# A change to a kernel

A Trainium2 kernel in raw Bass. Each change is traced through the code before it is run; then its result is given, and at the end why.

## The inputs

From the reference program:

~~~python
D_MODEL = 1024
BATCH = 1
SEQ = 256
DEPTH = 2
GRID_W = 64
CTX_LEN = 256
N_MIXERS = 4
HEAD_DIM = 64
ROPE_THETA = 10000.0
NA_HEADS = 16
NA_WIN_H = 8
NA_WIN_W = 16
GQA_HEADS = 16
GQA_KV_HEADS = 4
SWA_HEADS = 16
SWA_KV_HEADS = 2
SWA_WINDOW = 128
Q_BLOCK = 128
LRU_WIDTH = D_MODEL
LRU_BLOCKS = 16
LRU_BLOCK_DIM = LRU_WIDTH // LRU_BLOCKS
CONV_WIDTH = 4
LRU_C = 8.0
FFN_HIDDEN = ((8 * D_MODEL + 2) // 3 + 255) // 256 * 256
N_MOD = 6
EPS = 1e-6
MASK_VALUE = -1e30
N_NA_LAYERS = (DEPTH + 3) // N_MIXERS
N_GQA_LAYERS = (DEPTH + 2) // N_MIXERS
N_SWA_LAYERS = (DEPTH + 1) // N_MIXERS
N_LRU_LAYERS = DEPTH // N_MIXERS
CONV_WIDTH_2 = 3
A_HEADS = 8
A_HEAD_DIM = 64
A_WIDTH = A_HEADS * A_HEAD_DIM
POOL_WINDOWS = (2, 4, 8, 16)
B_GROUPS = len(POOL_WINDOWS)
B_GROUP_DIM = 128
B_WIDTH = B_GROUPS * B_GROUP_DIM
EVEN_IN = 3 * A_WIDTH + B_WIDTH
EVEN_MIX = A_WIDTH + B_WIDTH
CHUNK = 128
C_HEADS = 8
C_HEAD_DIM = 128
C_WIDTH = C_HEADS * C_HEAD_DIM
D_FF = 2816
def setup_inputs(seed=0):
    out = dict(first_inputs(seed))
    for name, value in second_inputs(seed + 1).items():
        if name != "x":
            out[name + "_2"] = value
    return out
def setup_inputs(seed=0):
    import zlib
    import numpy as np
    out = dict(_drawn_inputs(seed))
    spreads = {}
    factors = {'norm_mix': 8.0,
     'norm_ffn': 4.414,
     'na_rpb': 8.0,
     'gqa_q_gain': 8.0,
     'gqa_k_gain': 8.0,
     'sgu_norm_2': 3.973,
     'b_spatial_2': 2.812,
     'b_conv_ffn_2': 5.037}
    for name, (base, spread) in spreads.items():
        noise = np.random.default_rng([zlib.crc32(name.encode()), seed]).standard_normal(out[name].shape)
        drawn = base * np.exp(spread * noise) if base else spread * noise
        out[name] = __import__('jax').numpy.asarray(drawn.astype(out[name].dtype))
    for name, factor in factors.items():
        out[name] = (out[name] * factor).astype(out[name].dtype)
    return out
~~~

## The kernel

This version passes the check below. Parts that the changes do not touch are left out, as marked.

~~~python
from collections import namedtuple
from contextlib import ExitStack
import numpy as np
import concourse.bass as bass
from concourse import mybir
F32 = mybir.dt.float32
F32R = mybir.dt.float32r
ALU = mybir.AluOpType
ACT = mybir.ActivationFunctionType
AX = mybir.AxisListType
P = 128
D = 1024
KT = D // P
T = 256
# ... lines 15 to 22 left out
C_ID, C_ONE, C_EPS, C_BD, C_ROT, C_COS, C_SIN, C_CNT = 0, 128, 129, 130, 258, 386, 642, 898
NCONST = 962
V_ADAB, V_C, V_NMIX, V_NFFN, V_NFIN = 0, 96, 112, 128, 144
# ... lines 26 to 51 left out
    return c
class Engine:
    def __init__(self, e):
        self.e, self.past = e, {}
    def wait_ge(self, sem, value):
        if value > self.past.get(id(sem), 0):
            self.past[id(sem)] = value
            self.e.wait_ge(sem, value)
def semaphores(nc, stage, names):
# ... lines 61 to 69 stand in the diff
    with ExitStack() as ctx:
        pe, act, dve, pool, sp = (Engine(e) for e in (nc.tensor, nc.scalar, nc.vector, nc.gpsimd, nc.sync))
        def sb(name, shape, dt=F32):
            return ctx.enter_context(nc.sbuf_tensor(name, shape, dt))
        cst = sb("cst", [P, NCONST])
        vt = sb("vt", [P, 384])
        mod = sb("mod", [P, 2, 48, 2])
        coef = sb("coef", [P, 2, 2, 2, 8])
        four = sb("four", [P, 32])
# ... lines 79 to 93 left out
        def at(kib, name, shape, dt=F32):
            n = int(np.prod(shape[1:])) * 4
            assert kib * 1024 + n <= arena_size, (name, kib, n)
            return nc.alloc_sbuf_tensor_at(name, shape, dt, offset=arena + int(kib * 1024))
        psum = ctx.enter_context(nc.psum_tensor("psum", [P, 8, 512], F32))
        bank = [psum[:, i, :] for i in range(8)]
        stat = bank[7]
        qT = at(0, "qT0", [P, KT, TT])
        kT = at(16, "kT0", [P, KT, TT])
        vtok = at(32, "vtok0", [P, 4, D])
        bias_t = at(48, "bias", [P, 2, 2, 6, 64])
        xh0, xl0 = at(62, "xh0", [P, KT, TT], F32R), at(78, "xl0", [P, KT, TT], F32R)
        vrow = at(48, "vrow", [P, 3, P])
# ... lines 107 to 113 stand in the diff
        qh2, ql2 = at(0, "qh2", [P, KT, T], F32R), at(8, "ql2", [P, KT, T], F32R)
        kh2, kl2 = at(16, "kh2", [P, 4, TT], F32R), at(24, "kl2", [P, 4, TT], F32R)
        v2, rb1 = at(32, "v2", [P, 4, 256]), at(36, "rb1", [P, 2, T])
# ... lines 117 to 123 stand in the diff
        mixh, mixl = at(16, "mixh", [P, KT, T], F32R), at(24, "mixl", [P, KT, T], F32R)
        tmp = at(32, "ptmp", [P, 2, T])
        ws, wsT = at(46, "ws", [P, 8, P]), at(50, "wsT", [P, 8, P])
        bsp, sgn = at(54, "bsp", [1, D]), at(58, "sgn", [P, D])
        bsh, bsl, one_r = at(70, "bsh", [1, 4, 2, P], F32R), at(54, "bsl", [1, 4, 2, P], F32R), at(44, "one_r", [1, P], F32R)
        v = at(62, "v", [P, 2, D])
        mixh1, mixl1 = at(0, "mixh1", [P, KT, T], F32R), at(8, "mixl1", [P, KT, T], F32R)
        x5, a1 = at(78, "x5", [P, KT, 2, T], F32R), at(0, "a1", [P, FT, 2, T], F32R)
        xh5, xl5 = (x5[:, :, s, :] for s in range(2))
# ... lines 133 to 135 left out
        sums0 = sb("sums0", [P, 3, 32, 2])
        ident = cst[:, C_ID:C_ID + P]
# ... lines 138 to 150 left out
        def twice(ap):
            return ap[:, 0:T].unsqueeze(1).to_broadcast([P, 2, T])
# ... lines 153 to 157 left out
        def stage(name, chunks):
            steps = [(name, i) for i in range(len(chunks))]
            for step, src in zip(steps, chunks):
                where[step] = len(weights)
                weights.append(src)
            return steps
        def up_chunks(wa, wg, ca, cg, groups):
            return [c for i in groups for c in (cols(wa, ca + 256 * i), cols(wg, cg + 256 * i))]
# ... lines 166 to 168 left out
        THIRDS = [(0, 4), (4, 8), (8, 11)]
# ... lines 170 to 204 left out
        after = {i: [8 + i] for i in range(11)}
        after[10] = [18, 19]
# ... lines 207 to 219 left out
        W = semaphores(nc, "w", "hi lo used")
        def view(t, slot, src):
            _, nk, n = src
# ... lines 223 to 226 left out
        def sync_program():
# ... lines 228 to 233 left out
            for p, (kind, x) in enumerate(dma):
# ... lines 235 to 238 left out
                elif (kind, x) == ("w", 8):
                    sp.wait_ge(C.turned, 2)
                    load_bias(0)
                    load_bias(1)
                elif (kind, x) == ("w", first_o0 + 5):
                    for g in range(2, 8):
                        sp.wait_ge(A0.step, 2 * (g - 1))
                        load_bias(g)
                    sp.wait_ge(A0.pv, 16)
                    sp.wait_ge(A0.scaled, 16)
# ... lines 249 to 255 left out
                elif (kind, x) == ("w", first_o1 + 5):
                    sp.wait_ge(A1.s, base1.s + 16)
# ... lines 258 to 262 left out
                if p >= NRAW:
# ... lines 264 to 266 left out
                    else:
                        sp.wait_ge(W.hi, before + 1)
                        sp.wait_ge(W.lo, before + 1)
# ... lines 270 to 275 left out
        def split_hi(c):
# ... lines 277 to 282 left out
            act.e.activation(wh[:, c % NSPL, 0:z], raw[:, p % NRAW, 0:z], ACT.Copy).then_inc(W.hi, 1)
        def split_lo(c):
# ... lines 285 to 287 left out
            dve.wait_ge(W.hi, c + 1)
            dve.e.tensor_tensor(wl[:, c % NSPL, 0:z], raw[:, p % NRAW, 0:z], wh[:, c % NSPL, 0:z].bitcast(F32),
                                ALU.subtract).then_inc(W.lo, 1)
        def split_for(split, c):
            split(c + AHEAD)
        def taken(c):
            pe.wait_ge(W.lo, c + 1)
            return view(wh, c % NSPL, weights[c]), view(wl, c % NSPL, weights[c])
        def mm(o, l, r, start, stop, shared=False):
            return pe.e.matmul(o, l, r, start=start, stop=stop, skip_group_check=shared)
# ... lines 298 to 406 left out
        N = semaphores(nc, "norm", "stat root recip spread scaled xh xl coef copy")
# ... lines 408 to 412 left out
        def root_act(n, cols_):
            act.wait_ge(N.stat, n + 1)
            act.wait_ge(N.spread, n)
            act.e.activation(small[:, 24:24 + cols_], stat[:, 0:cols_], ACT.Sqrt, scale=1.0 / D, bias=epsc).then_inc(N.root, 1)
        def recip_dve(n, cols_):
            dve.wait_ge(N.root, n + 1)
            dve.e.reciprocal(small[:, 24:24 + cols_], small[:, 24:24 + cols_]).then_inc(N.recip, 1)
        def spread_pe(n, cols_):
            pe.wait_ge(N.recip, n + 1)
# ... lines 422 to 451 left out
        def coefs_dve(l, which):
            j = 1 if which == 0 else 4
            base = (V_NMIX if which == 0 else V_NFFN) + 8 * l
# ... lines 455 to 462 left out
        C = semaphores(nc, "c", "turned vt act dve")
# ... lines 464 to 486 left out
        def setup_pe():
            pe.wait_ge(L.cst, 16)
            pe.wait_ge(L.row0, 64)
            pe.e.transpose(bank[6][:, 0:P], vrow[:, 0, :], ident).then_inc(C.turned, 1)
# ... lines 491 to 504 left out
        def setup_act():
# ... lines 506 to 518 left out
            act.e.activation(small[:, 24:28], small[:, 16:20], ACT.Sqrt, scale=1.0 / D, bias=epsc).then_inc(N.root, 1)
# ... lines 520 to 547 left out
        def setup_dve():
            dve.e.memset(rstd[:, :], 0.0).then_inc(C.dve, 1)
            dve.wait_ge(L.cst, 16)
            dve.e.tensor_reduce(four[:, :], ident.rearrange("p (j r) -> p r j", j=4), AX.X, ALU.add).then_inc(C.dve, 1)
            dve.wait_ge(C.turned, 1)
# ... lines 553 to 602 left out
        B = semaphores(nc, "bias", "in0 in1 masked hi lo")
# ... lines 604 to 609 left out
        def bias_pool(g):
# ... lines 611 to 613 left out
            for half in range(2):
                b = bias_t[64 * half:64 * half + 64, s, :, :, :].rearrange("p a b c -> p (a b) c")
                lo, hi = b[:, :, 16:64], b[:, :, 0:48]
                pool.e.affine_select(out=lo, in_=lo, compare_op=ALU.is_ge, fill=MASK, base=55, pattern=[[0, 12], [-1, 48]],
                                     channel_multiplier=-1).then_inc(B.masked, 1)
                pool.wait_ge(B.masked, 4 * g + 2 * half + 1)
                pool.e.affine_select(out=hi, in_=hi, compare_op=ALU.is_ge, fill=MASK, base=-56, pattern=[[0, 12], [1, 48]],
# ... lines 621 to 623 left out
        def qkv0_first_pe():
# ... lines 625 to 652 left out
            for g in range(2):
                last = pe.e.transpose(bank[6][:, g * P:(g + 1) * P], vrow[:, g + 1, :], ident)
            last.then_inc(C.turned, 1)
# ... lines 656 to 693 left out
        def qkv0_act():
            for step in st_qkv0:
# ... lines 696 to 701 left out
                if i < 4:
                    act.wait_ge(W.used, c + 1)
                    for m in range(2):
                        act.e.activation(qT[:, 2 * i + m, :], b[m][:, :], ACT.Copy, scale=0.125).then_inc(Q0.act, 1)
# ... lines 706 to 710 left out
        def rest_dve():
            dve.wait_ge(C.turned, 2)
# ... lines 713 to 730 left out
                        dve.e.tensor_copy(kT[:, 2 * (i - 4) + m, :], b[m][:, :]).then_inc(Q0.dve, 1)
                    continue
                if i % 2:
                    for t in range(2, 4):
                        to, o = v0_tile((i - 8) // 2, t, c, dve)
                        dve.e.tensor_copy(to, o).then_inc(Q0.dve, 1)
        ATT = "s max exp recip turned copied_a copied_d spread pv scaled o_hi o_lo step"
        Steps = namedtuple("Steps", "first second before pv")
# ... lines 739 to 756 stand in the diff
                    for h in range(2):
                        done = mm(o[64 * h:64 * h + 64, 0:T], values(g, c, h), A_.pt[:, g % 2, h, c, :], c == 0, c == nc_ - 1)
                if last:
                    done.then_inc(S.pv, 1)
            def values_pe(i, before):
                for g in range(len(A_.groups)):
                    first, second = A_.steps.first[g] == i, A_.steps.second[g] == i
                    if first and not before or second and A_.steps.before[g] == before:
                        values_part(g, first, second)
            for i in range(A_.last):
                if i < n:
                    if i >= 2:
                        pe.wait_ge(S.exp, b_.exp + 2 * (i - 1))
# ... lines 770 to 774 left out
                if 0 <= j < n:
                    pe.wait_ge(S.exp, b_.exp + 2 * j + 2)
                    if j:
                        pe.wait_ge(S.copied_a, b_.copied_a + j)
                        pe.wait_ge(S.copied_d, b_.copied_d + j)
                    elif turn:
                        turn()
                    parts = A_.units[j][1]
                    for h in range(2):
                        for c in range(4 // parts):
                            for x in range(parts):
                                w = 4 // parts * x + c
                                last = pe.e.transpose(bank[4 + h][:, (parts * c + x) * P:(parts * c + x + 1) * P],
                                                      scr[:, 2 * (j % 3) + h, w * P:w * P + P], ident)
                    last.then_inc(S.turned, 1)
                values_pe(i, False)
        def turned(A_, j, h):
            g, parts, x, _ = A_.units[j]
            if parts == 2:
                return A_.pt[:, g % 2, h, 0:2, :].rearrange("p c q -> p (c q)"), bank[4 + h][:, :]
            return A_.pt[:, g % 2, h, :, x * P:x * P + P], bank[4 + h][:, :].rearrange("p (c q) -> p c q", q=P)
        def attention_act(A_):
            S, b_, n = A_.S, A_.base, A_.n
            for i in range(A_.last):
                j = i - 1
                if 0 <= j < n:
                    _, parts, _, at_ = A_.units[j]
                    nk = TT // parts
                    for h in range(2):
                        act.wait_ge(S.max, b_.max + 2 * j + h + 1)
                        if j >= 3:
                            act.wait_ge(S.turned, b_.turned + j - 2)
                        for x in range(parts):
                            w = slice(x * nk, x * nk + nk)
                            last = act.e.activation(scr[:, 2 * (j % 3) + h, w], bank[2 * (j % 2) + h][:, w], ACT.Exp,
                                                    bias=A_.sums[:, 0, at_ + x, h:h + 1], scale=A_.scale(j, h),
                                                    accum_out=A_.sums[:, 1, at_ + x, h:h + 1])
                        last.then_inc(S.exp, 1)
                j = i - 2
                if 0 <= j < n:
                    g = A_.units[j][0]
                    act.wait_ge(S.turned, b_.turned + j + 1)
                    if g >= 2:
                        act.wait_ge(S.pv, b_.pv + g - 1)
                    to, o = turned(A_, j, 0)
                    act.e.activation(to, o, ACT.Copy).then_inc(S.copied_a, 1)
                for g, pv in enumerate(A_.steps.pv):
                    if i == pv + 1:
                        act.wait_ge(S.pv, b_.pv + g + 1)
                        if g >= 2:
                            act.wait_ge(S.scaled, b_.scaled + g - 1)
                        act.e.activation(A_.rb[:, g % 2, :], bank[6 + g % 2][:, T:TT], ACT.Copy).then_inc(S.spread, 1)
                    elif i == pv + 2:
                        act.wait_ge(S.scaled, b_.scaled + g + 1)
                        act.e.activation(A_.hi(g), turned_o(g), ACT.Copy).then_inc(S.o_hi, 1)
        def attention_dve(A_, first, prep=None):
            S, b_, n = A_.S, A_.base, A_.n
            for i in range(A_.last):
                if i < n:
                    _, parts, _, at_ = A_.units[i]
                    dve.wait_ge(S.s, b_.s + i + 1)
                    first(i)
                    for h in range(2):
                        b = bank[2 * (i % 2) + h][:, :]
                        dve.e.tensor_reduce(A_.sums[:, 0, at_:at_ + parts, h], b if parts == 1 else two(b), AX.X, ALU.max,
                                            negate=True).then_inc(S.max if A_.rms is None else S.step, 1)
                    if A_.rms is not None:
                        m = A_.sums[:, 0, i, :]
                        dve.wait_ge(S.step, b_.step + 2 * i + 2)
# ... lines 844 to 857 stand in the diff
                    if i == pv + 1:
                        dve.wait_ge(S.pv, b_.pv + g + 1)
                        if g >= 2:
                            dve.wait_ge(S.o_hi, b_.o_hi + g - 1)
                        dve.wait_ge(S.spread, b_.spread + g + 1)
                        dve.e.tensor_tensor(turned_o(g), bank[6 + g % 2][:, 0:T], A_.rb[:, g % 2, :], ALU.mult).then_inc(S.scaled, 1)
                    elif i == pv + 2:
                        dve.wait_ge(S.scaled, b_.scaled + g + 1)
                        dve.wait_ge(S.o_hi, b_.o_hi + g + 1)
                        dve.e.tensor_tensor(A_.lo(g), turned_o(g), A_.hi(g).bitcast(F32), ALU.subtract).then_inc(S.o_lo, 1)
        def turned_o(g):
            return acc[:, g % 2 * T:g % 2 * T + T]
# ... lines 870 to 881 stand in the diff
            for qt in ((2, 3), (0,), (1,))[kind]:
                w = slice(qt * P, qt * P + P)
                for h in range(2):
                    r = slice(64 * h, 64 * h + 64)
                    if kind:
                        last = mm(b[h][:, :], qT[r, p, w], kT[r, p, :], True, True)
                    else:
                        last = mm(b[h][:, (qt - 2) * T:(qt - 1) * T], qT[r, p, w], kT[r, p, T:TT], True, True)
            last.then_inc(A0.s, 1)
# ... lines 891 to 893 left out
        def biased0(i):
            p, qt = i // 3, i % 3 - 1
            if qt >= 0:
                b = psum[:, 2 * (i % 2):2 * (i % 2) + 2, 0:T].rearrange("p h (r c) -> p h r c", c=64)
                dve.wait_ge(B.masked, 4 * p + 4)
                dve.e.tensor_tensor(b, b, bias_t[:, p % 2, :, 2 - 2 * qt:6 - 2 * qt, ::-1], ALU.add).then_inc(A0.step, 1)
                dve.wait_ge(A0.step, 2 * p + qt + 1)
        def attention0_pe():
# ... lines 902 to 911 left out
            attention_pe(C0, score0, values0, fill, turn, value)
        def attention0_act():
            attention_act(C0)
        def attention0_dve():
            attention_dve(C0, biased0, lambda i: ada_copy(LATE) if i == 1 else None)
# ... lines 917 to 920 left out
        def o0_pe():
            ada_fold(LATE)
            pe.wait_ge(A0.exp, 48)
            pe.wait_ge(A0.copied_a, 24)
            pe.wait_ge(A0.copied_d, 24)
            for step in st_o0:
# ... lines 927 to 930 left out
                group_T([x[:, :] for x in b], [where[step]], xh1, xl1, TT, lambda k: pe.wait_ge(A0.o_lo, 2 * k + 2), k_outer=i == 0)
# ... lines 932 to 947 left out
        def residual_dve(i, b, l, j, base):
            for m in range(2):
                for s in range(2):
                    k, w = 2 * i + m, slice(s * T, s * T + T)
                    dve.wait_ge(O0.res, base + 4 * i + 2 * m + s - 15)
# ... lines 953 to 975 left out
        G0 = semaphores(nc, "ffn0", "tanh g1 g2 hi lo copy1 sum1 copy2 sum2")
# ... lines 977 to 987 left out
        def ffn0_banks_pe(step):
            g, b, _ = groups0[step]
# ... lines 990 to 992 left out
        def ffn0_pe():
            for third, (up, dn) in enumerate(st_ffn0):
                base = 2 * THIRDS[third][0]
                for step in up + dn:
# ... lines 997 to 999 left out
                    else:
                        group_T(ffn0_banks_pe(step), [c], ah0, al0, TT, lambda k: pe.wait_ge(G0.lo, base + k + 1), k_outer=step[1] == 0)
# ... lines 1002 to 1006 left out
        def ffn0_act():
            for k in range(KT):
                normed_act(1, TT, 0, 1, xh2, k)
            for third, (up, dn) in enumerate(st_ffn0):
                p0 = THIRDS[third][0]
                for step in up:
# ... lines 1013 to 1019 left out
                    for m in range(2):
                        if p >= 3:
                            act.wait_ge(G0.lo, 2 * (p - 3) + m + 1)
                        act.e.activation(scr[:, (2 * p + m) % 6, :], a[m][:, :], ACT.Tanh, scale=0.5).then_inc(G0.tanh, 1)
                    for m in range(2):
                        act.wait_ge(G0.g2, 2 * p + m + 1)
                        act.e.activation(ah0[:, 2 * i + m, :], scr[:, (2 * p + m) % 6, :], ACT.Copy).then_inc(G0.hi, 1)
# ... lines 1027 to 1039 left out
        def ffn0_dve():
# ... lines 1041 to 1045 left out
            for third, (up, dn) in enumerate(st_ffn0):
                p0 = THIRDS[third][0]
                for step in up:
# ... lines 1049 to 1063 left out
                    for m in range(2):
                        dve.wait_ge(G0.hi, 2 * p + m + 1)
                        dve.e.tensor_tensor(al0[:, 2 * i + m, :], scr[:, (2 * p + m) % 6, :], ah0[:, 2 * i + m, :].bitcast(F32),
                                            ALU.subtract).then_inc(G0.lo, 1)
# ... lines 1068 to 1079 left out
        K1 = semaphores(nc, "k1", "square copy stat root wide spread rot cos sum ctx")
        R1 = semaphores(nc, "q1", "square copy stat rot cos sum root recip")
# ... lines 1082 to 1095 left out
        def qkv1_pe():
            group_T([x[:, :] for x in kbank], [c_qkv1[0]], xh3, xl3, TT, lambda k: pe.wait_ge(N.xl, 32 + 2 * k + 2), k_outer=True)
            def query_pe(i):
# ... lines 1099 to 1107 left out
                mm(aux[u][:, :], rot, slot(q_cp[i]), True, True).then_inc(R1.rot, 1)
            for i in range(4):
# ... lines 1110 to 1121 left out
                elif i == 1:
                    for m in range(2):
                        pe.wait_ge(K1.wide, 2 * m + 2)
# ... lines 1125 to 1127 left out
                elif i == 2:
                    for m in range(2):
                        aux_free(AUX_KROT[m])
                        pe.wait_ge(X1.free, m + 1)
                        mm(aux[AUX_KROT[m]][:, 0:T], rot, slot(k_cp[m])[:, 0:T], True, True).then_inc(K1.rot, 1)
# ... lines 1133 to 1141 left out
        def qkv1_act():
            for k in range(KT):
                normed_act(2, TT, 1, 0, xh3, k)
            def query_first(i):
# ... lines 1146 to 1149 left out
                if i == 3:
                    act.wait_ge(B.lo, QH + 1)
                act.e.activation(slot(q_sq[i]), qbank[i][:, :], ACT.Square).then_inc(R1.square, 1)
                act.e.activation(slot(q_cp[i]), qbank[i][:, :], ACT.Copy, scale=gain[:, 0:1]).then_inc(R1.copy, 1)
            def query_hi(i):
                act.wait_ge(R1.sum, i + 1)
                act.e.activation(qh2[:, 2 * i:2 * i + 2, :], two(slot(q_sq[i])), ACT.Copy).then_inc(B.hi, 1)
# ... lines 1157 to 1159 left out
            for m in range(2):
                act.e.activation(slot(k_sq[m]), kbank[m][:, :], ACT.Square).then_inc(K1.square, 1)
                act.e.activation(slot(k_cp[m]), kbank[m][:, :], ACT.Copy, scale=gain[:, 1:2]).then_inc(K1.copy, 1)
            for i in range(4):
                split_for(split_hi, c_qkv1[1 + i])
                if i == 0:
                    for m in range(2):
                        act.wait_ge(K1.stat, m + 1)
                        act.e.activation(rk[:, 8 * m:8 * m + 8], aux[m][:, 0:8], ACT.Sqrt, scale=1.0 / 64, bias=epsc).then_inc(K1.root, 1)
# ... lines 1169 to 1176 left out
                elif i == 3:
                    for m in range(2):
                        for kv in range(2):
                            act.wait_ge(K1.sum, 4 * m + 2 * kv + 2)
                            act.wait_ge(K1.ctx, 4 * m + 2 * kv + 2)
                            act.e.activation(kh2[:, 2 * m + kv, :], slot(k_out[m][kv]), ACT.Copy).then_inc(J0.hi, 1)
# ... lines 1183 to 1188 left out
            act.e.activation(rq[:, :], stat[:, 0:32], ACT.Sqrt, scale=1.0 / 64, bias=epsc).then_inc(R1.root, 1)
# ... lines 1190 to 1193 left out
        def qkv1_dve():
# ... lines 1195 to 1198 left out
            def query_turn(i):
                s, q, x = slot(q_sq[i]), slot(q_cp[i]), aux[AUX_Q[i]]
                tab = [t.unsqueeze(1).to_broadcast([P, 2, T]) for t in (cos, sin)]
# ... lines 1202 to 1209 left out
            def query_lo(i):
                dve.wait_ge(B.hi, QH + i + 1)
                dve.e.tensor_tensor(ql2[:, 2 * i:2 * i + 2, :], two(slot(q_sq[i])), qh2[:, 2 * i:2 * i + 2, :].bitcast(F32),
                                    ALU.subtract).then_inc(B.lo, 1)
            split_for(split_lo, c_qkv1[0])
            ada_copy(MORE)
            for i in range(4):
# ... lines 1217 to 1219 left out
                if i == 0:
                    for m in range(2):
                        r = rk[:, 8 * m:8 * m + 8]
                        dve.wait_ge(K1.root, m + 1)
                        dve.e.reciprocal(r, r).then_inc(K1.wide, 1)
                        dve.wait_ge(K1.wide, 2 * m + 1)
                        dve.e.tensor_copy(slot(k_wide[m]).rearrange("p (t d) -> p t d", d=64),
                                          r.unsqueeze(2).to_broadcast([P, 8, 64])).then_inc(K1.wide, 1)
# ... lines 1228 to 1247 left out
                elif i == 3:
                    for m in range(2):
                        for kv in range(2):
                            dve.wait_ge(J0.hi, KH + 2 * m + kv + 1)
                            dve.e.tensor_tensor(kl2[:, 2 * m + kv, :], slot(k_out[m][kv]), kh2[:, 2 * m + kv, :].bitcast(F32),
                                                ALU.subtract).then_inc(J0.lo, 1)
                if i >= 2:
                    query_lo(i - 2)
                if i:
                    query_turn(i - 1)
            split_for(split_lo, c_qkv1[5])
            query_lo(2)
            query_turn(3)
            dve.wait_ge(R1.root, 1)
            dve.e.reciprocal(rq[:, :], rq[:, :]).then_inc(R1.recip, 1)
            query_lo(3)
        A1 = A0
        base1 = A0._make([24, 48, 48, 24, 24, 24, 24, 16, 16, 16, 16, 16, 16])
        def rms1(j):
# ... lines 1267 to 1273 stand in the diff
            pe.wait_ge(J0.lo, KH + p // 2 + 1)
            pe.wait_ge(B.lo, QH + p // 2 + 1)
            for n, (x, y) in enumerate(((qh2, kh2), (qh2, kl2), (ql2, kh2))):
                for h in range(2):
                    r = slice(64 * h, 64 * h + 64)
                    last = mm(b[h][:, :], x[r, p, t * P:t * P + P], y[r, p // 2, :], n == 0, n == 2)
            last.then_inc(A1.s, 1)
            if i == 2:
# ... lines 1282 to 1288 left out
        def attention1_pe():
            pe.wait_ge(X1.free, AUX_Q[3] + 1)
            pe.wait_ge(R1.copy, 4)
            attention_pe(C1, score1, values1, last_values_pe)
        def attention1_act():
            act.wait_ge(R1.recip, 1)
            attention_act(C1)
        def attention1_dve():
# ... lines 1297 to 1300 left out
            dve.wait_ge(R1.recip, 1)
            attention_dve(C1, lambda i: None, last_values)
        DN = semaphores(nc, "down", "half res hi lo square sum sum2")
        downs = [DN._make([0] * 7)]
        class Down:
            def __init__(self, name, pieces, banks, src, free, gates, gain, to, n, double=False, wide=None):
                self.name, self.pieces, self.banks, self.src, self.free, self.gates, self.wide = name, pieces, banks, src, free, gates, wide
                self.gain, self.to, self.n, self.double = gain, to, n, double
                self.per = 2 if gates else 1
                self.at = downs[-1]
                mine = (3 * self.per if wide is not None else 0, 4 * self.per, 8 if to else 0, 8 if to and to[1] is not None else 0, 12 if double else 4, 4, 4 if double else 0)
                downs.append(DN._make(a + b for a, b in zip(self.at, mine)))
            def chunks(self, i):
                return [where[self.name, i * self.pieces + q] for q in range(self.pieces)]
        def down_pe(d, ready, ks=None):
            for i in range(4):
                d.free(i)
                if d.wide is not None and i < 3:
                    group_wide([psum[:, d.banks[i] + m, :] for m in range(2)], d.chunks(i), d.wide, ready, k_outer=i == 0)
                    continue
                group_T(halves(bank[d.banks[i]]), d.chunks(i), d.src[0], d.src[1], T, ready, k_outer=i == 0, ks=ks)
        def next_hi(d, i):
            act.wait_ge(DN.res, d.at.res + d.per * (i + 1))
            for k in (2 * i, 2 * i + 1):
                act.e.activation(d.to[0][:, k, :], hT[:, k, 0:T], ACT.Copy, scale=d.gain(k)).then_inc(DN.hi, 1)
        def next_lo(d, i):
            for k in (2 * i, 2 * i + 1):
                dve.wait_ge(DN.hi, d.at.hi + k + 1)
                dve.e.scalar_tensor_tensor(d.to[1][:, k, :], hT[:, k, 0:T], d.gain(k), d.to[0][:, k, :].bitcast(F32), ALU.mult,
                                           ALU.subtract).then_inc(DN.lo, 1)
        def next_square(d, i):
# ... lines 1332 to 1334 left out
            if d.double:
                to = two(acc2 if i == 0 else scr[:, 2 * i - 1, :])
                for m in range(2):
                    act.e.activation(to[:, m, :], hT[:, 2 * i + m, 0:T], ACT.Square, scale=vcol(V_NFIN + 2 * i + m)).then_inc(DN.square, 1)
        def next_sum(d, i):
            per = 3 if d.double else 1
            for t, sem, base, at_ in ((acc, DN.sum, d.at.sum, 2 * i - 2),) + (((acc2, DN.sum2, d.at.sum2, 2 * i - 1),) if d.double else ()):
                dve.wait_ge(DN.square, d.at.square + per * (i + 1))
                if i:
                    dve.wait_ge(sem, base + i - 1)
                    dve.e.tensor_tensor(t[:, :], t[:, :], scr[:, at_, :], ALU.add).then_inc(sem, 1)
                if i == 3:
                    dve.wait_ge(sem, base + 3)
# ... lines 1348 to 1365 left out
        def down_dve(d):
            for i in range(4):
# ... lines 1368 to 1377 left out
                if d.wide is not None and i < 3:
                    parts = [psum[:, d.banks[i]:d.banks[i] + 2, s * T:s * T + T] for s in range(2)]
                    for s in range(2):
# ... lines 1381 to 1383 left out
                        if d.gates is None:
                            dve.e.tensor_tensor(pair(hT, i), parts[s], pair(hT, i), ALU.add).then_inc(done, 1)
                        else:
                            for m in range(2):
                                k = 2 * i + m
                                dve.e.scalar_tensor_tensor(hT[:, k, 0:T], parts[s][:, m, :], mod_col(*d.gates, k, 0), hT[:, k, 0:T], ALU.mult,
# ... lines 1390 to 1400 left out
        O1 = Down("o1", 1, range(4), (xh4, xl4), lambda i: pe.wait_ge(A1.exp, base1.exp + 32), (1, 2), None, None, 3)
# ... lines 1402 to 1407 left out
        D1 = Down("dn1", 3, (2, 4, 0, 6), (ah1, al1), free1, (1, 5), lambda k: small[:, 44 + k:45 + k], (xh5, xl5), 4, double=True, wide=a1)
        def o1_pe():
            down_pe(O1, lambda k: pe.wait_ge(A1.o_lo, base1.o_lo + k + 1))
# ... lines 1411 to 1422 left out
        def ffn1_pe():
# ... lines 1424 to 1429 left out
            down_pe(D1, lambda k: pe.wait_ge(G0.lo, 22 + k // 2 + 1))
        def ffn1_act():
            for k in range(KT):
                normed_act(3, T, 1, 1, xh5, k)
            for g in range(22):
# ... lines 1435 to 1437 left out
                if g % 2 == 0:
                    t, u = tiles1(p)
                    if p >= 3:
                        act.wait_ge(G0.lo, 22 + p - 2)
                    act.e.activation(two(t), parts1(g)[1], ACT.Copy).then_inc(G0.copy1, 1)
                    act.wait_ge(G0.sum1, p + 1)
                    act.e.activation(u, t, ACT.Tanh, scale=0.5).then_inc(G0.tanh, 1)
                else:
# ... lines 1446 to 1449 left out
                    act.e.activation(ah1[:, 2 * p:2 * p + 2, :], two(t), ACT.Copy).then_inc(G0.hi, 1)
            down_act(D1)
        def ffn1_dve():
# ... lines 1453 to 1457 left out
            for g in range(22):
# ... lines 1459 to 1471 left out
                else:
# ... lines 1473 to 1476 left out
                    dve.wait_ge(G0.hi, 22 + p + 1)
                    hi, lo = (x[:, 2 * p:2 * p + 2, :] for x in (ah1, al1))
                    dve.e.tensor_tensor(lo, two(t), hi.bitcast(F32), ALU.subtract).then_inc(G0.lo, 1)
# ... lines 1480 to 1493 left out
        def double_act():
# ... lines 1495 to 1497 left out
            act.e.activation(f2, t, ACT.Sqrt, scale=1.0 / D, bias=epsc).then_inc(F.root, 1)
# ... lines 1499 to 1502 left out
        def double_dve():
            f1, f2, t = (small[:, c:c + 2] for c in (24, 26, 28))
            recip_dve(4, 2)
            dve.wait_ge(N.recip, 5)
# ... lines 1507 to 1510 left out
            dve.e.reciprocal(f2, f2).then_inc(F.step, 1)
# ... lines 1512 to 1514 left out
        E = semaphores(nc, "even", "wp evac prod tap last1 last0 conv step pooled turned hi_c lo_c scaled hi_p lo_p")
# ... lines 1516 to 1520 left out
        def pool_mm(x):
# ... lines 1522 to 1528 left out
            mm(pbank[x][:, 0:T], wp[:, g, :], scr[:, x, 0:T], True, True).then_inc(E.turned, 1)
        def even_pe():
            for j in range(8):
# ... lines 1532 to 1535 left out
                group_T(halves(ebank[j]), [c_even[j]], xh5, xl5, T, lambda k: pe.wait_ge(DN.lo, D1.at.lo + k + 1), k_outer=j == 0)
# ... lines 1537 to 1575 left out
        def even_act():
            def conv_act(i):
                for g in (2 * i, 2 * i + 1):
                    act.wait_ge(E.prod, g + 1)
                    act.e.activation(pr[:, 4 + g, :], scr[:, 4, (g % 2) * T:(g % 2) * T + T], ACT.Copy,
                                     scale=vcol(V_CONVA + 8 + g)).then_inc(E.tap, 1)
# ... lines 1582 to 1584 left out
            def pool_act(x):
                s = scr[:, x, 0:T]
                act.wait_ge(E.turned, x + 1)
                act.e.activation(s, pbank[x][:, 0:T], ACT.Copy, scale=vcol(V_PSC + POOLS[x])).then_inc(E.scaled, 1)
# ... lines 1589 to 1676 left out
        FW = semaphores(nc, "ffn2", "scaled tap last1 last0 silu again prod hi lo copy sum")
        GATE, VALUE = (0, 2), (slice(4, 6), slice(6, 8))
        class Ffn2:
            def __init__(self, name, layer, src, to, n, before):
                self.name, self.layer, self.src, self.to, self.n, self.before = name, layer, src, to, n, before
                self.at = FW._make([layer * 11 * x for x in (1, 2, 2, 2, 1, 2, 1, 1, 1, 2, 1)])
        def ffn2_pe(f, d):
            for g in range(22):
                p, ready = g // 2, lambda k: pe.wait_ge(DN.lo, f.before.at.lo + k + 1)
# ... lines 1686 to 1701 left out
            else:
                down_pe(d, lambda k: pe.wait_ge(FW.lo, f.at.lo + k // 2 + 1))
# ... lines 1704 to 1709 left out
        def ffn2_act(f, d):
            def copy(p):
                s, _ = ffn2_tile(p)
                act.wait_ge(W.used, where[f.name, 2 * p] + 1)
                if p >= 3:
                    act.wait_ge(FW.lo, f.at.lo + p - 2)
# ... lines 1716 to 1728 left out
            def silu_hi(p):
# ... lines 1730 to 1733 left out
                act.e.activation(f.to[0][:, 2 * p:2 * p + 2, :], two(s), ACT.Copy).then_inc(FW.hi, 1)
# ... lines 1735 to 1752 left out
        def ffn2_dve(f, d):
            def scaled(p):
                s, _ = ffn2_tile(p)
# ... lines 1756 to 1770 left out
            def product(p):
                s, _ = ffn2_tile(p)
# ... lines 1773 to 1779 left out
                dve.wait_ge(FW.hi, f.at.hi + p + 1)
                hi, lo = (t[:, 2 * p:2 * p + 2, :] for t in f.to)
                dve.e.tensor_tensor(lo, two(s), hi.bitcast(F32), ALU.subtract).then_inc(FW.lo, 1)
# ... lines 1783 to 1808 left out
        U = semaphores(nc, "odd", "loaded masked turned wst b_hi b_lo v square sum root recip vn gate scaled gelu prod hi lo")
# ... lines 1810 to 1860 left out
        def odd_act():
# ... lines 1862 to 1866 left out
            for j in range(8):
# ... lines 1868 to 1876 left out
                if 1 <= j < 5:
                    for i in ((0, 1), (2,), (3,), ())[j - 1]:
                        act.wait_ge(W.used, c_odd[i] + 1)
                        for t in range(2):
                            act.e.activation(v[:, t, 256 * i:256 * i + 256], bank[i][:, 256 * t:256 * t + 256], ACT.Gelu,
                                             scale=small[:, 24 + t:25 + t]).then_inc(U.v, 1)
# ... lines 1883 to 2075 left out
~~~

## The check

Each version is built for the chip and then run in the instruction-level simulator with its race detector on. The run must end, and the outputs must be finite and agree with the reference within bounds. A version can fail by a data race, a semaphore race, a deadlock, NaN or inf, wrong values, a read of memory that it has not written, or a refusal by the build. The simulator fills memory that was never written with NaN and refuses most reads of bytes that still belong to an earlier tile. The race detector takes semaphore waits and drains, with what follows from them, as order. Queue order serves between TensorE's matmuls and transposes, except in the row-tile case below; on another engine it does not order a compute instruction's write after an earlier compute instruction's read, whatever the distance. It also counts as data races, when nothing orders them, two engines on one PSUM bank and 32-partition quadrant, reads included; two matmuls from different row tiles of one tiling mode into one bank and quadrant; and two Pool instructions in which different Q7 cores both read or both write the same 16 partitions, the cores being counted from each operand's start partition. A wait on an engine's compute instruction covers its earlier compute instructions. Most reads of SBUF or PSUM bytes last written under another tensor's name are refused, padding included.

## Change 1, to the kernel above

~~~diff
--- before.py
+++ after.py
@@ -61,9 +61,9 @@
     names = names.split()
     return namedtuple(stage, names)(*[nc.alloc_semaphore(f"{stage}_{n}") for n in names])
 class Attention:
-    def __init__(self, S, base, units, groups, steps, pt, rb, sums, scale, rms, hi, lo):
+    def __init__(self, S, base, units, groups, steps, pt, rb, wide, sums, scale, rms, hi, lo):
         self.S, self.base, self.units, self.groups, self.steps = S, base, units, groups, steps
-        self.pt, self.rb, self.sums, self.scale, self.rms, self.hi, self.lo = pt, rb, sums, scale, rms, hi, lo
+        self.pt, self.rb, self.wide, self.sums, self.scale, self.rms, self.hi, self.lo = pt, rb, wide, sums, scale, rms, hi, lo
         self.n = len(units)
         self.last = 1 + max(steps.pv) + 2
 def program(nc, ins, out):
@@ -107,7 +107,7 @@
         pre = {kib: at(kib, f"pre{kib}", [P, 1, 2048]) for kib in (0, 8, 16, 24, 32, 40, 54, 62, 70, 78, 86)}
         hn = at(32, "hn", [P, KT, TT])
         cz = rstd[:, :].rearrange("p (k n) -> p k n", k=KT)
-        pt0, rb0 = at(70, "pt0", [P, 2, 2, 4, T]), at(86, "rb0", [P, 2, T])
+        pt0, rb0, wide0 = at(70, "pt0", [P, 2, 2, 4, T]), at(86, "rb0", [P, 2, T]), at(54, "wide0", [P, 2, 2, 2, 64])
         xh1, xl1 = at(0, "xh1", [P, KT, TT], F32R), at(16, "xl1", [P, KT, TT], F32R)
         xh2, xl2 = at(54, "xh2", [P, KT, TT], F32R), at(70, "xl2", [P, KT, TT], F32R)
         ah0, al0 = at(0, "ah0", [P, 8, TT], F32R), at(16, "al0", [P, 8, TT], F32R)
@@ -117,7 +117,7 @@
         xh3, xl3 = at(48, "xh3", [P, KT, TT], F32R), at(64, "xl3", [P, KT, TT], F32R)
         hs_t = at(80, "hs_t", [P, 7, TT])
         xh4, xl4 = at(48, "xh4", [P, KT, T], F32R), at(56, "xl4", [P, KT, T], F32R)
-        pt1 = at(64, "pt1", [P, 2, 2, 4, T])
+        pt1, wide1 = at(64, "pt1", [P, 2, 2, 4, T]), at(38, "wide1", [P, 2, 2, 2, 64])
         acc2 = at(74, "acc2", [P, TT])
         wp = at(44, "wp", [P, 4, P])
         pr = at(0, "proj", [P, 16, T])
@@ -739,18 +739,16 @@
         def attention_pe(A_, score, values, behind_two=None, turn=None, value=None):
             S, b_, n = A_.S, A_.base, A_.n
             def values_part(g, first, last):
-                at_, u, nc_ = A_.groups[g]
+                u, nc_ = A_.groups[g]
                 o = bank[6 + g % 2]
                 if first:
-                    pe.wait_ge(S.recip, b_.recip + u + 1)
+                    pe.wait_ge(S.recip, b_.recip + 2 * u + 2)
                     if g == 0 and value:
                         value()
                     if g >= 2:
                         pe.wait_ge(S.scaled, b_.scaled + g - 1)
                     for x in range(2):
-                        for h in range(2):
-                            mm(o[64 * h:64 * h + 64, T + x * P:T + x * P + P], A_.sums[:, 2, at_ + x, h:h + 1].to_broadcast([P, 64]),
-                               ident, True, True)
+                        pe.e.transpose(o[:, T + x * P:T + x * P + P], A_.wide[:, g % 2, x, :, :].rearrange("p h d -> p (h d)"), ident)
                     pe.wait_ge(S.copied_a, b_.copied_a + u + 1)
                     pe.wait_ge(S.copied_d, b_.copied_d + u + 1)
                 for c in range(0 if first else nc_ // 2, nc_ if last else nc_ // 2):
@@ -844,14 +842,17 @@
                         dve.e.tensor_tensor(m, m, A_.rms(i), ALU.mult).then_inc(S.max, 2)
                 j = i - 2
                 if 0 <= j < n:
-                    g, parts, _, at_ = A_.units[j]
-                    dve.wait_ge(S.turned, b_.turned + j + 1)
+                    g, parts, x, at_ = A_.units[j]
+                    dve.wait_ge(S.exp, b_.exp + 2 * j + 2)
+                    dve.e.reciprocal(A_.sums[:, 2, at_:at_ + parts, :], A_.sums[:, 1, at_:at_ + parts, :]).then_inc(S.recip, 1)
                     if g >= 2:
                         dve.wait_ge(S.pv, b_.pv + g - 1)
+                    dve.wait_ge(S.recip, b_.recip + 2 * j + 1)
+                    dve.e.tensor_copy(A_.wide[:, g % 2, x:x + parts, :, :],
+                                      A_.sums[:, 2, at_:at_ + parts, :].unsqueeze(3).to_broadcast([P, parts, 2, 64])).then_inc(S.recip, 1)
+                    dve.wait_ge(S.turned, b_.turned + j + 1)
                     to, o = turned(A_, j, 1)
                     dve.e.tensor_copy(to, o).then_inc(S.copied_d, 1)
-                    dve.wait_ge(S.exp, b_.exp + 2 * j + 2)
-                    dve.e.reciprocal(A_.sums[:, 2, at_:at_ + parts, :], A_.sums[:, 1, at_:at_ + parts, :]).then_inc(S.recip, 1)
                 if prep:
                     prep(i)
                 for g, pv in enumerate(A_.steps.pv):
@@ -870,12 +871,12 @@
         A0 = semaphores(nc, "att", ATT)
         J0 = semaphores(nc, "split", "hi lo")
         units0 = [(2 * p + (kind > 0), 2 if kind == 0 else 1, max(kind - 1, 0), 4 * p + (0, 2, 3)[kind]) for p in range(8) for kind in range(3)]
-        groups0_ = [(4 * p + 2 * lat, 3 * p + 2 * lat, 4 if lat else 2) for p in range(8) for lat in range(2)]
+        groups0_ = [(3 * p + 2 * lat, 4 if lat else 2) for p in range(8) for lat in range(2)]
         steps0 = Steps(*zip(*[((3 * p + 5, 3 * p + 6, True, 3 * p + 6) if lat else (3 * p + 4, 3 * p + 4, False, 3 * p + 4))
                               for p in range(8) for lat in range(2)]))
         def side0(g):
             return slice(0, T) if g % 2 else slice(T, TT)
-        C0 = Attention(A0, A0._make([0] * len(A0)), units0, groups0_, steps0, pt0, rb0, sums0, lambda j, h: 1.0, None,
+        C0 = Attention(A0, A0._make([0] * len(A0)), units0, groups0_, steps0, pt0, rb0, wide0, sums0, lambda j, h: 1.0, None,
                        lambda g: xh1[:, g // 2, side0(g)], lambda g: xl1[:, g // 2, side0(g)])
         def score0(i, b):
             p, kind = i // 3, i % 3
@@ -1267,7 +1268,7 @@
             p, t = j // 2, j % 2
             return rq[:, 16 * t + 2 * p:16 * t + 2 * p + 2]
         steps1 = Steps([2 * g + 4 for g in range(8)], [2 * g + 5 for g in range(8)], [False] * 8, [2 * g + 5 for g in range(8)])
-        C1 = Attention(A1, base1, [(j // 2, 1, j % 2, j) for j in range(16)], [(2 * g, 2 * g + 1, 4) for g in range(8)], steps1, pt1, rb1,
+        C1 = Attention(A1, base1, [(j // 2, 1, j % 2, j) for j in range(16)], [(2 * g + 1, 4) for g in range(8)], steps1, pt1, rb1, wide1,
                        sums0, lambda j, h: rms1(j)[:, h:h + 1], rms1, lambda g: xh4[:, g, :], lambda g: xl4[:, g, :])
         def score1(i, b):
             p, t = i // 2, i % 2
~~~

### Trace

1. The hunks in order.
 - `Attention.__init__` gains a `wide` argument.
 - `wide0` is placed at 54 KiB, `[P, 2, 2, 2, 64]`, which is 2048 bytes per partition.
 - `wide1` is placed at 38 KiB, same shape.
 - `values_part` unpacks `u, nc_`. It waits on `S.recip` at `b_.recip + 2 * u + 2`, and two `transpose` calls of `A_.wide` into columns T..TT of bank 6 + g % 2 replace four matmuls.
 - `attention_dve` moves the reciprocal up and adds a broadcast `tensor_copy` into `wide`. Both increment `S.recip`. The wait on `S.turned` moves below them.
 - `groups0_` and the C1 groups drop their first field, and C0 and C1 pass `wide0` and `wide1`.

2. Space and arguments. `bias_t` is 2·2·6·64·4 = 6144 bytes at 48 KiB, so it ends at 54 KiB, where `wide0` takes 54 to 56. `xh0` starts at 62. `rb1` is 2 KiB at 36 KiB and ends at 38; `wide1` takes 38 to 40. `kl2` ends at 32, `v2` at 36, and `xh4` begins at 48. `pre54` shares the bytes of `wide0`; the order of its last users lies in left-out lines. Both constructors pass `wide` after `rb`, as the signature has it. No overlap of `wide0` or `wide1` shows with the tensors live in either attention.

3. Is the broadcast copy the right shape? `sums[:, 2, at_:at_ + parts, :]` is `[P, parts, 2]`; `unsqueeze(3)` and the broadcast give `[P, parts, 2, 64]`. The destination is `wide[:, g % 2, x:x + parts, :, :]`. For kind 0, `parts` = 2 and x = 0, filling both query halves. For kinds 1 and 2, x = 0 and 1 with `parts` = 1. In the second attention x = j % 2. All entries of a slot are written before its group needs them. The shapes close.

4. Is the transpose legal and equal to the old product? The input is `[128, 128]` with h and d flattened; the output is 128 partitions by 128 fp32 columns in PSUM. Row 64h + d then holds the reciprocal of head h for query q, which is what the old broadcast matmul gave. Each transpose may clear written-bits of the bank, but the values matmuls into columns 0:T open with `c == 0` afterwards, so no open sum is lost. This closes.

5. Slot reuse of `wide`: group g rewrites slot g % 2 after `dve.wait_ge(S.pv, b_.pv + g - 1)`. That wait means groups 0 to g−2 have finished; the transposes of group g−2 precede its `pv` increment on TensorE. The reuse is ordered by `S.pv`.

6. The counts of `S.recip` in the first attention, with base 0. The DVE increments twice per unit. Unit 0: the reciprocal takes it to 1, `dve.wait_ge(S.recip, 1)` passes, and the copy takes it to 2. Unit 12: 25, wait 25, then 26. Unit 23: 47, wait 47, then 48. TensorE waits 2u + 2: group 0 has u = 0, wait 2; group 1 has u = 2, wait 6; group 15 has u = 23, wait 48. All agree. The first attention ends with `S.recip` at 48.

7. What base does the second attention use on the same semaphores? `A1 = A0`, and `base1 = A0._make([24, 48, 48, 24, 24, 24, 24, 16, ...])` over `"s max exp recip turned ..."`. The fourth field, `recip`, is 24. That matched one increment per unit over 24 units. `max` and `exp` are 48 because they count two per unit, and `recip` now does too, yet no hunk touches the `base1` line. The base is short by 24.

8. DVE in the second attention. At i = 2, j = 0: the reciprocal writes `sums0[:, 2, 0:1, :]` and raises `recip` from 48 to 49. Then `dve.wait_ge(S.recip, 24 + 1)` asks for 25, but `Engine.wait_ge` has already recorded 47 for this semaphore, so no wait is emitted. The `tensor_copy` reads the same `sums0` bytes directly behind the reciprocal. For j = 0 to 3, g is below 2, so no `S.pv` wait falls between them either. At j = 12 the wait is for 49, emitted but met long before, at the first unit. At j = 15 it asks for 55 while the reciprocal of that unit gives 79.

9. Does DVE queue order save this pair? The Trainium skill's page on VectorE (DVE perf modes) says the flush after each operation does not make a same-engine read-after-write safe, and that a tail of what was just written can be read stale without a semaphore. Between compute instructions, the check takes queue order only for TensorE's matmuls and transposes, outside the row-tile case. Nothing else orders the copy behind the reciprocal, so this is an unordered write and read of `sums0` on every schedule.

10. TensorE in the second attention. Group 0, u = 1, at i = 4: the wait asks for 24 + 4 = 28, already passed at 48. The transposes of earlier iterations wait on `copied_d`, whose increment follows the `wide` copy in the DVE queue, and may cover units 0 and 1. The definition of j there is left out, so early groups are not decided. Group 7 has u = 15 at i = 18. The wait asks for 24 + 32 = 56, where 80 is needed. Any transpose of unit j waits on `copied_d` only for units below j, so the last, j = 15, covers unit 14 at most. The `copied_d` wait for unit 15 stands after the two new transposes. `S.scaled` at 16 + 6 covers only groups up to 5. From the printed waits, the transpose of unit 15's half of `wide1` is therefore not held behind its write; the left-out lines of this loop could add a wait.

11. Could waiting for ever result? Every changed wait asks for too little, never too much; `S.turned` and `S.exp` come from TensorE and ScalarE steps that do not depend on the moved lines. No cycle shows. `sums0` was written under its own name in the first attention, so the early read is not a refused read.

12. Weighing. The first attention traces clean. In the second, the stale base of `recip` removes the order between the reciprocal and the broadcast copy at unit 0, certain and met first; the last group's transpose is a further unordered read. Wrong values could follow, but the detector would meet the unordered accesses first. The forecast is a data race on `sums0` in the second attention.

Verdict before the run: it fails with a data race (chance of passing: 3 in 100).

### Result

The version failed with a data race.

~~~text
RaceCondition: Single-core race (core 0)
READ(sums0) without proper synchronization with prior op WRITE(sums0) which is DVE instruction #570, but this READ is only synchronized with DVE instructions through #568.
Prior Instruction I-3875 : DVE Reciprocal wait:S[att_exp]>=50 out=[dt.float32@sums0_set+128:[[192, 128], [1, 2]]] in=[dt.float32@sums0_set+64:[[192, 128], [1, 2]]]  update:S[att_recip]++1
Current Instruction I-3876 : DVE TensorCopy out=[dt.float32@wide1_89_set:[[512, 128], [1, 128]]] in=[dt.float32@sums0_set+128:[[192, 128], [1, 2], [0, 64]]]  update:S[att_recip]++1
~~~

## Trying a fix

Steps 7 and 8 found this fault: `base1` starts `recip` at 24 instead of 48, so I-3876, the copy into `wide1`, reads `sums0` behind reciprocal I-3875 (DVE #570) with order only through #568. Correcting the base also mends step 10's TensorE waits.

~~~diff
--- before.py
+++ after.py
@@ -1264,5 +1264,5 @@
             query_lo(3)
         A1 = A0
-        base1 = A0._make([24, 48, 48, 24, 24, 24, 24, 16, 16, 16, 16, 16, 16])
+        base1 = A0._make([24, 48, 48, 48, 24, 24, 24, 16, 16, 16, 16, 16, 16])
         def rms1(j):
             p, t = j // 2, j % 2
~~~

The first copy now waits for 49, which exceeds the recorded 47 and is reached only by its own reciprocal. The last copy waits for 79, and group 7's transposes wait for 80, the final count. No wait exceeds what the DVE supplies before it. What remains is a left-out use of the base, or an unordered reuse of the bytes at 38 KiB, which the first fault could have hidden. Both look unlikely. Chance of passing: 90 in 100.

The patched version passed the check.

The run confirms that this one-field patch passes the check; the patched version was not run on a chip. It cures the fault: the copy now waits for its own reciprocal. Nothing of the change is given up. Step 10's waits are corrected by the same field, but no run showed them failing, so their mending is computed, not tested alone. No further printed place needs mending.

## Why change 1 failed

The deciding rule is the check's: between compute instructions, queue order serves only for TensorE's matmuls and transposes, outside the row-tile case, so a DVE read behind a DVE write needs order from a wait that is really emitted, or from a drain; here no drain stands between the two. Before the change, one raise per unit made 24 the right base, and the old wait for the reciprocal was TensorE's.

A chip would likely be harmed (not run): the Trainium skill's page on VectorE reports that back-to-back operations without a semaphore read a just-written statistic stale, despite the pipeline flush.

The trace in hindsight. Steps 7 to 9 decided it, and they hold.

Step 11 is false where `S.turned` and `S.exp` "do not depend on the moved lines". TensorE waits `b_.copied_d + j` before its transposes, and that increment stands behind the moved lines; ScalarE in turn waits on `S.turned`. The dependence reaches only earlier units, so no cycle follows. Its "Every changed wait asks for too little" holds only for the waits on `S.recip` in the second attention; in the first they ask for exactly the right counts, as step 6 shows.

Step 10's second fault, 56 where 80 is needed, partly rests on left-out lines; the patched version waits for 80. Step 2 left the last users of `pre54` open; the passing run settles that for the check.

To carry over. When a change alters how often a semaphore is raised per unit, recount every base that a later stage carries for it, and test each wait against the value already recorded, since a base that is too low can drop the wait silently or let it be met too early.
